# A change to a kernel

A Trainium2 kernel in Tile for eight cores. Each change is traced through the code before it is run; then its result is given, and at the end why.

## The inputs

From the reference program:

~~~python
D_MODEL = 1024
BATCH = 1
SEQ = 1024
DEPTH = 1
HEAD_DIM = 64
N_HEADS_DIL = 8
N_HEADS_SB = 8
D_DIL = N_HEADS_DIL * HEAD_DIM
D_SB = N_HEADS_SB * HEAD_DIM
D_MIX = D_DIL + D_SB
DILATION_PATTERNS = ((128, 1), (512, 4), (2048, 16))
SB_BLOCK = 128
N_GROUPS = 4
EXPERTS_PER_GROUP = 8
N_EXPERTS = N_GROUPS * EXPERTS_PER_GROUP
TOP_K = 2
D_FF_EXPERT = D_MODEL // 2
MOE_BLOCK = 128
NORM_EPS = 1e-6
kernel_name = "hymba_dilated_stickbreak_hmoe_block"
_drawn_inputs = setup_float32
def setup_float32(seed: int = 0) -> dict:
    key = jax.random.key(0)
    ks = jax.random.split(key, 16)
    d = D_MODEL
    def nrm(k, shape, std):
        return jax.random.normal(k, shape, jnp.float32) * std
    return {
        "x": nrm(ks[0], (BATCH, SEQ, d), 1.0),
        "c": nrm(ks[1], (BATCH, d), 1.0),
        "w_ada": nrm(ks[2], (DEPTH, d, 6 * d), 0.5 * d ** -0.5),
        "b_ada": nrm(ks[3], (DEPTH, 6 * d), 0.02),
        "g_mix": 1.0 + nrm(ks[4], (DEPTH, d), 0.02),
        "w_in": nrm(ks[5], (DEPTH, d, 3 * D_MIX), d ** -0.5),
        "g_dil_out": 1.0 + nrm(ks[6], (DEPTH, D_DIL), 0.02),
        "g_sb_out": 1.0 + nrm(ks[7], (DEPTH, D_SB), 0.02),
        "w_out": nrm(ks[8], (DEPTH, D_MIX, d), D_MIX ** -0.5),
        "g_ffn": 1.0 + nrm(ks[9], (DEPTH, d), 0.02),
        "w_group": nrm(ks[10], (DEPTH, d, N_GROUPS), d ** -0.5),
        "w_expert": nrm(ks[11], (DEPTH, d, N_EXPERTS), d ** -0.5),
        "w_gate": nrm(ks[12], (DEPTH, N_EXPERTS, d, D_FF_EXPERT), d ** -0.5),
        "w_up": nrm(ks[13], (DEPTH, N_EXPERTS, d, D_FF_EXPERT), d ** -0.5),
        "w_down": nrm(ks[14], (DEPTH, N_EXPERTS, D_FF_EXPERT, d), D_FF_EXPERT ** -0.5),
        "g_final": 1.0 + nrm(ks[15], (d,), 0.02),
    }
def setup_float32(seed=0):
    import zlib
    import numpy as np
    out = dict(_drawn_inputs(seed))
    spreads = {}
    factors = {'g_mix': 6.093, 'g_dil_out': 8.0, 'g_sb_out': 8.0, 'g_ffn': 6.319, 'g_final': 2.863}
    for name, (base, spread) in spreads.items():
        noise = np.random.default_rng([zlib.crc32(name.encode()), seed]).standard_normal(out[name].shape)
        drawn = base * np.exp(spread * noise) if base else spread * noise
        out[name] = __import__('jax').numpy.asarray(drawn.astype(out[name].dtype))
    for name, factor in factors.items():
        out[name] = (out[name] * factor).astype(out[name].dtype)
    return out
def setup_inputs():
    return {k: jnp.asarray(v).astype(jnp.bfloat16) for k, v in setup_float32(0).items()}
~~~

## The kernel

This version passes the check below. Parts that the changes do not touch are left out, as marked.

~~~python
import math
import ml_dtypes
import numpy as np
import concourse.bass as bass
from concourse import mybir
from concourse.libnrt import CoreAddress, get_dma_mask_from_physical
from concourse.replica_groups import logical_to_physical_core_id
DT = mybir.dt
F32, F32R, BF16, FP16, I32 = DT.float32, DT.float32r, DT.bfloat16, DT.float16, DT.int32
ACTF = mybir.ActivationFunctionType
ALU = mybir.AluOpType
AX = mybir.AxisListType
# ... lines 13 to 33 left out
def _tables():
# ... lines 35 to 44 left out
    ident = np.eye(128)
# ... lines 46 to 49 left out
    c16 = np.concatenate([np.ascontiguousarray(t).view(np.uint16) for t in parts], axis=1)
# ... lines 51 to 66 left out
def kernel(tc, ins, outs):
# ... lines 68 to 75 left out
    pid = nc.sync.partition_id()
    h_dram = nc.dram_tensor("h_all", [1024, 1024], BF16)
    y_dram = nc.dram_tensor("y_all", [1152, 1024], BF16)
    with tc.sbuf_pool(name="keep", bufs=1) as kp, tc.psum_pool(name="ps", bufs=1) as ps:
        pj = tc.alloc_tile_pool(name="pj", bufs=4, space=bass.MemoryType.PSUM)
        def wide(name="wide"):
            return pz.tile([128, 1024], F32, name=name, tag="wide")
        def bank(name, tag="acc", dt=F32):
            return ps.tile([128, 2048 // (4 if dt in (F32, F32R) else 2)], dt, name=name, tag=tag, bufs=2 if tag == "tp" else 1)
        def rsqrt(y, ms, t):
            nc.vector.tensor_scalar(t.bitcast(I32), ms.bitcast(I32), 1, None, op0=ALU.logical_shift_right)
            nc.vector.tensor_scalar(y.bitcast(I32), t.bitcast(I32), -1.0, 1597463007.0, op0=ALU.mult, op1=ALU.add)
            for _ in range(3):
                nc.vector.tensor_mul(t, y, y)
                nc.vector.scalar_tensor_tensor(t, t, -0.5, ms, op0=ALU.mult, op1=ALU.mult)
                nc.vector.scalar_tensor_tensor(y, t, 1.5, y, op0=ALU.add, op1=ALU.mult)
        def inv_rms(pool, name, ss, n, width):
            ms = pool.tile([128, width], F32, name=name + "_ms")
            t = pool.tile([128, width], F32, name=name + "_t")
            y = pool.tile([128, width], F32, name=name)
            nc.vector.tensor_scalar(ms[:], ss, 1.0 / n, EPS, op0=ALU.mult, op1=ALU.add)
            rsqrt(y[:], ms[:], t[:])
            return y
        def keep_warm(dst, src, n):
            for _ in range(n):
                nc.tensor.matmul(dst[:, 0:512], ident[:], src, start=True, stop=True)
        def load_expert(pool, e, after=None):
            wg = pool.tile([128, 8, 512], BF16, name=f"wg{e}")
            if after is not None:
                nc.gpsimd.tensor_copy(wg[0 : after.shape[0], 0, 0:1], after)
            wu = pool.tile([128, 8, 512], BF16, name=f"wu{e}")
            wd = pool.tile([128, 4, 1024], BF16, name=f"wd{e}")
            nc.sync.dma_start(out=wg[:], in_=ins["w_gate"][0, e].rearrange("(t p) f -> p t f", p=128))
            nc.sync.dma_start(out=wu[:], in_=ins["w_up"][0, e].rearrange("(t p) f -> p t f", p=128))
            nc.sync.dma_start(out=wd[:], in_=ins["w_down"][0, e].rearrange("(t p) f -> p t f", p=128))
            return wg, wu, wd
        ident = kp.tile([128, 128], BF16, name="ident")
        c16 = kp.tile([128, c16_np.shape[1]], BF16, name="c16")
        c32 = kp.tile([128, 129], F32, name="c32")
        mask = c16[:, 0:1024].bitcast(FP16)
        sbmask = c16[:, 1024:1152].bitcast(FP16)
        ident_a = c16[:, 1152:1280].bitcast(FP16)
        upper = c16[:, 1280:1408]
        slots = c16[:, 1408:1536]
        ident32 = c32[:, 0:128]
        spare = c32[:, 128:129]
        ones32 = kp.tile([128, 64], F32, name="ones32")
        nc.vector.memset(ones32[:], 1.0)
        ones16 = kp.tile([128, 128], BF16, name="ones16")
        nc.vector.memset(ones16[:], 1.0)
        ident_r = kp.tile([128, 128], F32R, name="ident_r")
# ... lines 127 to 139 stand in the diff
        sel16 = kp.tile([32, 4], BF16, name="sel16")
        gfin = kp.tile([128, 1024], BF16, name="gfin")
        wrs = kp.tile([128, 8, 36], F32, name="wrs")
# ... lines 143 to 149 stand in the diff
        qb = {"s": qa["s"], "d": qk.tile([128, 1024], BF16, name="qb_d")}
# ... lines 151 to 161 stand in the diff
            row = lambda name, p: ins[name][0, :].rearrange("(t p) -> t p", p=p)
            xs = s0.tile([128, 8, 1024], BF16, name="xs")
            x_src = ins["x"][0].rearrange("(t p) d -> p t d", p=128)
            b6 = s0.tile([6, 128], BF16, name="b6")
            nc.sync.dma_start(out=v4[0:8, :], in_=row("c", 128))
            nc.scalar.dma_start(out=ident[:], in_=id_d[:, :])
            nc.sync.dma_start(out=wa[:, 0:4, :], in_=wa_src[:, 0:4, :])
            nc.sync.dma_start(out=b6[:], in_=row("b_ada", 128))
            nc.scalar.dma_start(out=wa[:, 4:8, :], in_=wa_src[:, 4:8, :])
            nc.sync.dma_start(out=c32[:], in_=c32_d[:, 0:129])
            shifts = s0.tile([128, 256], F32, name="shifts")
            step, carry = shifts[:, 0:128], shifts[:, 128:256]
            nc.sync.dma_start(out=v4[8:16, :], in_=row("g_mix", 128))
            nc.sync.dma_start(out=xs[:, 0:4, :], in_=x_src[:, 0:4, :])
            w = s0.tile([128, 8, 6, 64], BF16, name="w")
            for j, off in enumerate((1536, 2048, 0, 512, 1024, 2560)):
                nc.sync.dma_start(out=w[:, :, j, :], in_=ins["w_in"][0, :, bass.ds(pid * 64 + off, 64)].rearrange("(t p) e -> p t e", p=128))
# ... lines 179 to 183 left out
            ss = s0.tile([128, 8], F32, name="ss")
            junk = s0.tile([128, 1024], BF16, name="junk")
            def turn(t):
                xp = bank("xp", "tp", BF16)
                for k in range(8):
                    nc.tensor.transpose(xp[:, 128 * k : 128 * k + 128], xs[:, t, 128 * k : 128 * k + 128], ident[:])
# ... lines 190 to 192 left out
            vps = bank("vps", "op", BF16)
            nc.tensor.transpose(vps[:, 0:8], v4[0:8, :], ident[0:8, 0:8])
            nc.vector.tensor_copy(vT[:, 0:8], vps[:, 0:8])
            ce = s0.tile([128, 8], F32, name="ce")
            nc.scalar.activation(ce[:], vT[:, 0:8], ACTF.Tanh, scale=0.5)
            nc.vector.tensor_scalar(ce[:], ce[:], 0.5, 0.5, op0=ALU.mult, op1=ALU.add)
            nc.vector.tensor_mul(ce[:], ce[:], vT[:, 0:8])
            chl = s0.tile([128, 8, 2], BF16, name="chl")
            nc.vector.tensor_copy(chl[:, :, 0], ce[:])
            nc.vector.tensor_sub(chl[:, :, 1], ce[:], chl[:, :, 0])
            mps = bank("mps")
# ... lines 204 to 206 left out
            mine = s0.tile([128, 6], F32, name="mine")
            mview = mps[:, 0:12].rearrange("p (b k) -> p b k", k=2)
            msum = s0.tile([128, 6], F32, name="msum")
            nc.vector.tensor_copy(msum[:], mview[:, :, 0])
            nc.vector.tensor_add(mine[:], mview[:, :, 1], msum[:])
            m6 = bank("m6", "op")
            nc.tensor.transpose(m6[0:6, 0:128], mine[:], ident32)
            mrow = s0.tile([6, 128], F32, name="mrow")
            nc.vector.tensor_add(mrow[:], m6[0:6, 0:128], b6[:])
            mall = s0.tile([6, 8, 128], F32, name="mall")
            with tc.collective(replica_groups=GROUPS, shared_outs=[mall[:]], sems=1) as cc:
                (recv,) = cc.sems
                inc = cc.remote_dma_broadcast_einops(mall[:], mrow[:], remote_sem=recv, repeat="R p f -> S p R f")
                cc.wait_inc(recv, inc, acquire=[mall[:]])
            nc.gpsimd.tensor_copy(xs[0:6, 4, 0:1], mrow[:, 0:1])
            nc.sync.dma_start(out=xs[:, 4:8, :], in_=x_src[:, 4:8, :])
            nc.vector.tensor_copy(ident_r[:], ident32)
            vps1 = bank("vps1", "acc", BF16)
            nc.tensor.transpose(vps1[:, 0:16], v4[0:16, :], ident[0:16, 0:16])
            nc.vector.tensor_copy(vT[:, 8:16], vps1[:, 8:16])
# ... lines 227 to 247 stand in the diff
            keep_warm(q00, xs[:, 0, 0:512], 3)
            mtp = bank("mtp", "op")
            for r in range(8):
                nc.tensor.transpose(mtp[:, 6 * r : 6 * r + 6], mall[:, r, :], ident32[0:6, 0:6])
            nc.vector.tensor_copy(modT[:], mtp[:, 0:48])
            s_mix = s0.tile([128, 8], F32, name="s_mix")
            nc.vector.scalar_tensor_tensor(s_mix[:], modT[:, 8:16], 1.0, vT[:, 8:16], op0=ALU.add, op1=ALU.mult)
# ... lines 255 to 257 left out
            shl = s0.tile([128, 8, 2], BF16, name="shl")
# ... lines 259 to 264 left out
            half = s0.tile([128, 1], F32, name="half")
            nc.gpsimd.memset(half[:], 1.0)
            nc.gpsimd.memset(half[0:64, :], 0.125)
        def norms(hf):
            tt = slice(4 * hf, 4 * hf + 4)
            ms = s0.tile([128, 4], F32, name="ms", tag="ms", bufs=2)
            t = s0.tile([128, 4], F32, name="mt", tag="mt", bufs=2)
            y = rstd[:, tt]
            nc.vector.tensor_scalar(ms[:], ss[:, tt], 1.0 / 1024, EPS, op0=ALU.mult, op1=ALU.add)
            yield nc.vector.tensor_scalar(t[:].bitcast(I32), ms[:].bitcast(I32), 1, None, op0=ALU.logical_shift_right)
            yield nc.vector.tensor_scalar(y.bitcast(I32), t[:].bitcast(I32), -1.0, 1597463007.0, op0=ALU.mult, op1=ALU.add)
            for _ in range(3):
                yield nc.vector.tensor_mul(t[:], y, y)
                yield nc.vector.scalar_tensor_tensor(t[:], t[:], -0.5, ms[:], op0=ALU.mult, op1=ALU.mult)
                yield nc.vector.scalar_tensor_tensor(y, t[:], 1.5, y, op0=ALU.add, op1=ALU.mult)
        def contract(g, hf, qp, only=None):
            for t in range(8) if only is None else (only,):
                for k, ww in enumerate((wh, wl)):
                    nc.tensor.matmul(qp, ww[:, t, 128 * g : 128 * g + 128], xT[:, t, 512 * hf : 512 * hf + 512], start=t == 0 and k == 0, stop=t == 7 and k == 1)
        def evict(g, h, hf, qp):
            sl = slice(512 * hf, 512 * hf + 512)
            f = pr1.tile([128, 512], F32, name="qkf", tag="qkf", bufs=2)
            nc.vector.tensor_mul(f[:], qp, rbc[:, sl])
            lo, hi = slice(0, 64), slice(64, 128)
# ... lines 289 to 358 left out
        for t in range(8):
            nc.scalar.activation(wh[:, t, :], wflat[:, t, :], ACTF.Copy, scale=s_mix[:, t : t + 1])
            nc.vector.scalar_tensor_tensor(wl[:, t, :], wflat[:, t, :], s_mix[:, t : t + 1], wh[:, t, :], op0=ALU.mult, op1=ALU.subtract)
# ... lines 362 to 364 left out
            for g, qp in enumerate((q00, q10)):
# ... lines 366 to 368 left out
        for t in range(4, 8):
            nc.scalar.activation(junk[:], xs[:, t, :], ACTF.Square, accum_out=ss[:, t : t + 1])
# ... lines 371 to 376 left out
        vp0 = one("vp0")
# ... lines 378 to 384 left out
        q01, q11 = one("q01"), one("q11")
# ... lines 386 to 389 left out
        vp1 = one("vp1")
# ... lines 391 to 394 left out
        contract(1, 1, q11[:])
        steps(0)
        steps(1)
        ends()
        evict(1, "d", 1, q11[:])
# ... lines 400 to 413 stand in the diff
        state = {}
        def scores(head, i):
            n = 128 * (i + 1)
            z = wide("z")
            q = slice(128 * i, 128 * i + 128)
            for a in range(0, n, 512):
                b = min(a + 512, n)
                last = b == n
                nc.tensor.matmul(z[:, a:b], qa[head][:, q], ka[head][:, a:b], start=True, stop=False)
                nc.tensor.matmul(z[:, a:b], qb[head][:, q], kb[head][:, a:b], start=False, stop=head == "s" and not last)
                if head == "d":
# ... lines 425 to 428 left out
            state["z", head, i] = z
        def peak(i):
            nm = at.tile([128, 1], F32, name="nm", tag="nm", bufs=4)
            nc.vector.tensor_reduce(nm[:], state["z", "d", i][:, 0 : 128 * (i + 1)], AX.X, ALU.max, negate=True)
            state["m", i] = nm
        def soften(i):
            n = 128 * (i + 1)
            z = state.pop(("z", "d", i))
            wt = at.tile([128, 1024], F32R, name="wt", tag="wt", bufs=3)
            nm = state.pop(("m", i))
            nc.scalar.activation(wt[:, 0:n], z[:, 0:n], ACTF.Exp, bias=nm[:], accum_out=den[:, i : i + 1])
            state["w", "d", i] = wt
        def remain(i):
            n = 128 * (i + 1)
            z = state.pop(("z", "s", i))
            kpt = at.tile([128, 1024], F32, name="kpt", tag="kpt", bufs=2)
            nc.scalar.activation(kpt[:, 0:n], z[:, 0:n], ACTF.Tanh, scale=-0.5)
            nc.gpsimd.tensor_scalar(kpt[:, 0:n], kpt[:, 0:n], 0.5, 0.5, op0=ALU.mult, op1=ALU.add)
            state["k", i] = kpt
        def sticks(i):
            n = 128 * (i + 1)
            kpt = state.pop(("k", i))
            wt = at.tile([128, 1024], F32R, name="wt", tag="wt", bufs=3)
            nc.vector.tensor_tensor_scan(wt[:, 0:n][:, ::-1], kpt[:, 0:n][:, ::-1], kpt[:, 0:n][:, ::-1], 1.0, ALU.mult, ALU.min)
            state["w", "s", i] = wt
        def flip(head, i):
            wt = state.pop(("w", head, i))
            pT = at.tile([128, 8, 128], F32R, name="pT", tag="pT", bufs=3)
            for k0 in range(0, i + 1, 4):
                kn = min(4, i + 1 - k0)
                tp = bank("tp", "tp")
                for k in range(kn):
                    nc.tensor.matmul(tp[:, 128 * k : 128 * k + 128], wt[:, 128 * (k0 + k) : 128 * (k0 + k) + 128], ident_r[:], start=True, stop=True)
                src = tp[:, 0 : 128 * kn].rearrange("p (k q) -> p k q", k=kn)
                if head == "d" and k0 == 0:
                    nc.vector.tensor_copy(pT[:, k0 : k0 + kn, :], src)
                else:
                    nc.scalar.copy(pT[:, k0 : k0 + kn, :], src)
            state["p", head, i] = pT
        def values(head, i, grp):
            pT = state.pop(("p", head, i))
            i0, m = min(grp), len(grp)
            if i == grp[0]:
                state["op", head] = bank("op_" + head, "op" if head == "d" else "acc")
            op = state["op", head]
            c = 128 * (i - i0)
            for j in range(i + 1):
                nc.tensor.matmul(op[:, c : c + 128], vv[head][:, j, :], pT[:, j, :], start=j == 0, stop=j == i)
# ... lines 477 to 517 stand in the diff
                nc.vector.tensor_copy(ghl[:, g, :, 0], modT[:, c0 : c0 + 8])
                nc.vector.tensor_sub(ghl[:, g, :, 1], modT[:, c0 : c0 + 8], ghl[:, g, :, 0])
            for g, dst in enumerate((gate_mix, gate_ffn)):
                for hf in range(2):
                    gp = bank("gp", "op" if hf else "acc")
                    for t in range(4):
                        for k in range(2):
                            nc.tensor.matmul(gp[:, 128 * t : 128 * t + 128], ghl[:, g, 4 * hf + t, k : k + 1].to_broadcast([128, 128]), ident[:], start=k == 0, stop=k == 1)
                    nc.scalar.copy(dst[:, 512 * hf : 512 * hf + 512], gp[:])
                    if hf:
                        yield
            nc.vector.scalar_tensor_tensor(s_ffn[:], modT[:, 32:40], 1.0, vT[:, 16:24], op0=ALU.add, op1=ALU.mult)
            nc.vector.tensor_mul(wrs[:], wr[:], s_ffn[:].unsqueeze(2).to_broadcast([128, 8, 36]))
            lbp = bank("lbp", "op")
            for t in range(8):
# ... lines 533 to 560 stand in the diff
        lead = 1
        s_at = lambda c: c if 0 <= c < 8 else None
        d_at = lambda c: 7 + lead - c if lead <= c < 8 + lead else None
        manual = tc.manual_schedule(engines={mybir.EngineType.PE, mybir.EngineType.DVE, mybir.EngineType.Activation})
        manual.__enter__()
# ... lines 566 to 572 stand in the diff
            if s_at(c - 1) is not None:
                flip("s", s_at(c - 1))
            if d_at(c) is not None:
                soften(d_at(c))
            if s_at(c + 1) is not None:
                scores("s", s_at(c + 1))
                remain(s_at(c + 1))
            if c < 2:
                for _ in range(2 if c else 1):
                    next(gates, None)
            if s_at(c) is not None:
                sticks(s_at(c))
            if d_at(c - 1) is not None:
# ... lines 586 to 621 stand in the diff
            for k in range(4):
                nc.tensor.transpose(tp[:, 128 * k : 128 * k + 128], x1[:, 512 * hf + 128 * k : 512 * hf + 128 * k + 128], ident32)
            nc.scalar.copy(x1T[:, 4 * hf : 4 * hf + 4, :], tp[:].rearrange("p (k q) -> p k q", k=4))
        ss2s = mo.tile([128, 1], F32, name="ss2s")
        nc.vector.tensor_add(ss2s[:], ss2[:, 0:1], ss2[:, 1:2])
        r2 = inv_rms(mo, "r2", ss2s[:], 1024, 1)
        lp = bank("lp")
# ... lines 629 to 631 left out
        nc.vector.scalar_tensor_tensor(lg[:], lp[:, 0:36], r2[:], lb[:], op0=ALU.mult, op1=ALU.add)
        gm = mo.tile([128, 1], F32, name="gm")
        nc.vector.tensor_reduce(gm[:], lg[:, 0:4], AX.X, ALU.max)
# ... lines 635 to 637 left out
        nc.vector.tensor_scalar(ngm[:], gm[:], -1.0, None, op0=ALU.mult)
        nc.scalar.activation(ge[:], lg[:, 0:4], ACTF.Exp, bias=ngm[:], accum_out=gs[:])
        pen = mo.tile([128, 4], F32, name="pen")
        nc.vector.tensor_scalar(pen[:], lg[:, 0:4], gm[:], -1e30, op0=ALU.is_lt, op1=ALU.mult)
        le = mo.tile([128, 32], F32, name="le")
        nc.vector.tensor_tensor(le[:].rearrange("p (g e) -> p g e", g=4), lg[:, 4:36].rearrange("p (g e) -> p g e", g=4), pen[:].unsqueeze(2).to_broadcast([128, 4, 8]), ALU.add)
# ... lines 644 to 646 left out
        nc.vector.tensor_scalar(nm1[:], top[:, 0:1], -1.0, None, op0=ALU.mult)
        e2 = mo.tile([128, 1], F32, name="e2")
        nc.scalar.activation(e2[:], top[:, 1:2], ACTF.Exp, bias=nm1[:])
        ee = mo.tile([128, 32], F32, name="ee")
        nc.scalar.activation(ee[:], le[:], ACTF.Exp, bias=nm1[:])
        den = mo.tile([128, 1], F32, name="den")
        nc.vector.scalar_tensor_tensor(den[:], e2[:], 1.0, gs[:], op0=ALU.add, op1=ALU.mult)
        nc.vector.reciprocal(den[:], den[:])
        wt32 = mo.tile([128, 32], F32, name="wt32")
        nc.vector.scalar_tensor_tensor(wt32[:], le[:], top[:, 1:2], ee[:], op0=ALU.is_ge, op1=ALU.mult)
        nc.vector.tensor_scalar(wt32[:], wt32[:], den[:], None, op0=ALU.mult)
        wtp = bank("wtp", "op")
# ... lines 659 to 663 left out
        nc.scalar.activation(warm[:], wt32[0:1, 0:1], ACTF.Silu)
        with tc.collective(replica_groups=GROUPS, shared_outs=[wta[:]], sems=1) as cc:
            (recv,) = cc.sems
            inc = cc.remote_dma_broadcast_einops(wta[:].rearrange("p r k f -> p r (k f)"), wtm[:].rearrange("p k f -> p (k f)"), remote_sem=recv, repeat="R p f -> S p R f")
            cc.wait_inc(recv, inc, acquire=[wta[:]])
        xn = mo.tile([128, 1024], BF16, name="xn")
        nc.vector.tensor_copy(xn[0:32, 0:1], wtm[:, 1, 0:1])
        nc.vector.tensor_scalar(xn[:], x1[:], r2[:], None, op0=ALU.mult)
        with tc.collective(replica_groups=GROUPS, shared_outs=[h_dram[:, :]], sems=1) as cc:
# ... lines 673 to 678 stand in the diff
        manual = tc.manual_schedule(engines={mybir.EngineType.DVE})
        manual.__enter__()
        wp = bank("wp")
        for c in range(8):
            for k in range(2):
# ... lines 684 to 688 left out
        nc.vector.tensor_scalar(off[:], wv[:, :, 0, :], 0.0, 4096.0, op0=ALU.is_le, op1=ALU.mult)
        nc.vector.tensor_copy(info[:, :, :, 3:5].rearrange("p c e k -> p c k e"), wv)
        pp = bank("pp", "op")
        nc.tensor.matmul(pp[:, 0:32], upper, mk16[:].rearrange("p c e -> p (c e)"), start=True, stop=False)
        for c in range(7):
            nc.tensor.matmul(pp[:, 4 * c + 4 : 32], ones16[:], mk16[:, c, :].unsqueeze(1).to_broadcast([128, 7 - c, 4]), start=False, stop=c == 6)
# ... lines 695 to 700 left out
        def run_round(pool, most):
            for e in range(4):
                ph = pool.tile([128, 8, 128], BF16, name="ph", tag="ph", bufs=min(most, 2))
                nc.vector.tensor_tensor(ph[:], slots.unsqueeze(1).to_broadcast([128, 8, 128]), posb[:, :, e].unsqueeze(2).to_broadcast([128, 8, 128]), ALU.is_equal)
                ip = bank("ip", "op")
                for c in range(8):
                    nc.tensor.matmul(ip[:, 0:5], ph[:, c, :], info[:, c, e, :], start=c == 0, stop=c == 7)
                src_row = pool.tile([128, 1], I32, name="src_row", tag="src_row", bufs=min(most, 4))
                iraw = pool.tile([128, 5], F32, name="iraw", tag="iraw", bufs=min(most, 4))
                nc.vector.tensor_copy(iraw[:], ip[:, 0:5])
                nc.vector.scalar_tensor_tensor(src_row[:], iraw[:, 1:2], 128.0, iraw[:, 0:1], op0=ALU.mult, op1=ALU.add)
                row = pool.tile([128, 1], F32, name="row", tag="row", bufs=min(most, 4))
                nc.vector.scalar_tensor_tensor(row[:], iraw[:, 1:2], 128.0, iraw[:, 0:1], op0=ALU.mult, op1=ALU.add)
                pad = pool.tile([128, 1], F32, name="pad", tag="pad", bufs=min(most, 4))
                nc.vector.scalar_tensor_tensor(pad[:], iraw[:, 2:3], spare, spare, op0=ALU.mult, op1=ALU.subtract)
                dst_row = pool.tile([128, 1], I32, name="dst_row", tag="dst_row", bufs=min(most, 4))
                nc.vector.tensor_sub(dst_row[:], row[:], pad[:])
                wslot = pool.tile([128, 1], F32, name="wslot", tag="wslot", bufs=min(most, 4))
                nc.vector.tensor_add(wslot[:], iraw[:, 3:4], iraw[:, 4:5])
                yield e, src_row, dst_row, wslot
        def block(pool, most, e, src_row, dst_row, wslot):
            if True:
                xg = pool.tile([128, 1024], BF16, name="xg", tag="xg", bufs=min(most, 4))
                nc.gpsimd.indirect_dma_start(out=xg[:], out_offset=None, in_=h_dram[:, :], in_offset=bass.IndirectOffsetOnAxis(ap=src_row[:], axis=0))
                xgp = bank("xgp", "tp", BF16)
                for k in range(8):
                    nc.tensor.transpose(xgp[:, 128 * k : 128 * k + 128], xg[:, 128 * k : 128 * k + 128], ident[:])
                xgT = pool.tile([128, 8, 128], BF16, name="xgT", tag="xgT", bufs=min(most, 2))
                for k in range(8):
                    src = xgp[:, 128 * k : 128 * k + 128]
                    if k % 2:
                        nc.scalar.activation(xgT[:, k, :], src, ACTF.Identity, scale=s_ffn[:, k : k + 1], bias=modT[:, 24 + k : 25 + k])
# ... lines 733 to 752 stand in the diff
                        nc.scalar.activation(y[:, sl], yw[:], ACTF.Copy, scale=wslot[:])
                    else:
# ... lines 755 to 761 stand in the diff
        eps = mo.tile([128, 1], F32, name="eps")
        nc.vector.memset(eps[:], EPS)
        root = mo.tile([128, 1], F32, name="root")
        nc.scalar.activation(root[0:1, :], y_last[0:1, 0:1], ACTF.Square)
        nc.scalar.activation(root[0:1, :], root[0:1, :], ACTF.Sqrt)
        nc.vector.tensor_sub(posf, pp[:, 0:32], off[:].rearrange("p c e -> p (c e)"))
        cmax = mo.tile([128, 1], F32, name="cmax")
        nc.vector.tensor_reduce(cmax[:], pp[:, 64:68], AX.X, ALU.max)
        nc.vector.tensor_scalar(cmax[:], cmax[:], 1.0 / CAP, -1.0 / CAP - 0.5 + 0.5 / CAP, op0=ALU.mult, op1=ALU.add)
        nc.vector.tensor_scalar(cmax[:], cmax[:], 0.0, None, op0=ALU.max)
        extra = kp.tile([1, 1], I32, name="extra")
        nc.vector.tensor_copy(extra[:], cmax[0:1, :])
        n_extra = nc.values_load(extra[0:1, 0:1], min_val=0, max_val=1024 // CAP)
        with tc.If(n_extra > 0):
            with tc.For_i(0, n_extra, 1):
                nc.vector.tensor_scalar(posf, posf, -float(CAP), None, op0=ALU.add)
                nc.vector.tensor_copy(posb[:], pos[:])
                with tc.sbuf_pool(name="again", bufs=1) as again:
                    for slot in run_round(again, 1):
# ... lines 781 to 787 stand in the diff
                src = y_dram[0:1024, 512 * hf : 512 * hf + 512].rearrange("(s p) f -> p s f", p=128)
                incs.append(cc.remote_dma_broadcast_einops(t[:], src, remote_sem=cc.sems[hf], rearrange="R p S f -> S p R f"))
# ... lines 790 to 795 stand in the diff
            sl = slice(512 * hf, 512 * hf + 512)
            for r in range(8):
# ... lines 798 to 813 stand in the diff
            for arm in tc.SwitchCoreId([mybir.EngineType.Pool, mybir.EngineType.SP], n=128):
                rank = arm.logical % 8
                phys = lambda r: logical_to_physical_core_id(arm.logical - rank + r, arm.node_id_4)
                mask_to_0 = lambda r: get_dma_mask_from_physical(phys(r), phys(0))
                cols = [slice(512 * hf, 512 * hf + 512) for hf in range(2)]
                if rank:
                    to = CoreAddress.from_physical(phys(0))
                    for t, sl, sem in zip(every, cols, cc.sems):
                        cc.remote_dma(t[:, rank, :], fin[:, sl], remote_sem=sem, pid=to.pnc, routing_id=to.rid, dma_engine_mask=mask_to_0(rank))
                else:
                    nc.sync.dma_start(out=rows[:, 0, :], in_=fin[:])
                    cc.wait_entry_barrier(synchronizes=[t[:] for t in every])
                    arrivals = sum(bin(mask_to_0(r)).count("1") for r in range(1, 8))
                    for t, sl, sem in zip(every, cols, cc.sems):
                        cc.wait_inc(sem, arrivals, acquire=[t[:]])
                        for r, n in ((1, 3), (4, 4)):
                            nc.sync.dma_start(out=rows[:, r : r + n, sl], in_=t[:, r : r + n, :])
        mo.release()
        ex.release()
        pz.release()
~~~

## The check

Each version is built for the chip and then run in the instruction-level simulator with its race detector on. The run must end, and the outputs must be finite and agree with the reference within bounds. A version can fail by a data race, a semaphore race, a deadlock, NaN or inf, wrong values, a read of memory that it has not written, or a refusal by the build. The simulator fills memory that was never written with NaN and refuses most reads of bytes that still belong to an earlier tile. Tile gives a tile its slot at its first write; tiles of one tag take their slots in the order in which the code first writes them, while other ready work may be reordered; a deadlock over slots is found when the kernel is built. The race detector takes semaphore waits and drains, with what follows from them, as order. Queue order serves between TensorE's matmuls and transposes, except in the row-tile case below; on another engine it does not order a compute instruction's write after an earlier compute instruction's read, whatever the distance. It also counts as data races, when nothing orders them, two engines on one PSUM bank and 32-partition quadrant, reads included; two matmuls from different row tiles of one tiling mode into one bank and quadrant; and two Pool instructions in which different Q7 cores both read or both write the same 16 partitions, the cores being counted from each operand's start partition. A wait on an engine's compute instruction covers its earlier compute instructions. Most reads of SBUF or PSUM bytes last written under another tensor's name are refused, padding included.

## Change 1, to the kernel above

~~~diff
--- before.py
+++ after.py
@@ -127,13 +127,14 @@
         ones_r = kp.tile([64, 2], F32R, name="ones_r")
         nc.vector.tensor_copy(ones_r[:], ones32[0:64, 0:2])
         modT = kp.tile([128, 48], F32, name="modT")
-        vT = kp.tile([128, 40], F32, name="vT")
+        vT = kp.tile([128, 24], F32, name="vT")
         s_ffn = kp.tile([128, 8], F32, name="s_ffn")
         gate_mix = kp.tile([128, 1024], F32, name="gate_mix")
         gate_ffn = kp.tile([128, 1024], BF16, name="gate_ffn")
         x_own = kp.tile([128, 1024], BF16, name="x_own")
         xs1 = kp.tile([128, 1024], F32, name="xs1")
-        w_out = kp.tile([128, 8, 1024], BF16, name="w_out")
+        gains = kp.tile([64, 2], F32, name="gains")
+        gains16 = kp.tile([64, 2], BF16, name="gains16")
         wr = kp.tile([128, 8, 36], BF16, name="wr")
         sel = kp.tile([32, 4], F32, name="sel")
         info = kp.tile([128, 8, 4, 5], BF16, name="info")
@@ -143,7 +144,8 @@
         lb = kp.tile([128, 36], F32, name="lb")
         wta = kp.tile([32, 8, 2, 128], BF16, name="wta")
         qk = tc.alloc_tile_pool(name="qkv", bufs=1, reuse_waits="tile")
-        o_mine = {h: qk.tile([64, 8, 128], F32, name=f"o_{h}") for h in "sd"}
+        pay = {h: qk.tile([128, 8, 130], BF16, name=f"pay_{h}") for h in "sd"}
+        got = {h: qk.tile([128, 8, 130], BF16, name=f"got_{h}") for h in "sd"}
         qa = {h: qk.tile([128, 1024], BF16, name=f"qa_{h}", tag=f"qa_{h}") for h in "sd"}
         ka = {h: qk.tile([128, 1024], BF16, name=f"ka_{h}", tag=f"ka_{h}") for h in "sd"}
         kb = {h: qk.tile([128, 1024], BF16, name=f"kb_{h}", tag=f"kb_{h}") for h in "sd"}
@@ -151,11 +153,10 @@
         vs = qk.tile([128, 8, 128], F32R, name="vs", tag="vs")
         vd = qk.tile([128, 8, 128], F32R, name="vd")
         vv = {"s": vs, "d": vd}
-        oa_d = qk.tile([64, 8, 128], F32, name="oa_d")
         pr1 = tc.alloc_tile_pool(name="proj", bufs=1, side="right")
         s0 = tc.alloc_tile_pool(name="st0", bufs=1)
         if True:
-            v4 = s0.tile([40, 128], BF16, name="v4")
+            v4 = s0.tile([24, 128], BF16, name="v4")
             nc.vector.memset(v4[:], 0.0)
             wa = s0.tile([128, 8, 768], BF16, name="wa")
             wa_src = ins["w_ada"][0].rearrange("(t p) f -> p t f", p=128)
@@ -227,21 +228,20 @@
             for t in range(4):
                 turn(t)
                 nc.scalar.activation(junk[:], xs[:, t, :], ACTF.Square, accum_out=ss[:, t : t + 1])
-            nc.gpsimd.tensor_copy(w_out[0:6, 0, 0:1], mall[:, 0, 0:1])
+            nc.gpsimd.tensor_copy(c16[0:6, 0:1], mall[:, 0, 0:1])
             nc.sync.dma_start(out=c16[:], in_=c16_d[:, :])
             nc.sync.dma_start(out=shifts[:], in_=c32_d[:, 129:385])
             nc.sync.dma_start(out=kb["d"][64:66, :], in_=alibi_d[bass.ds(pid, 1), :, :].rearrange("o r k -> (o r) k"))
             nc.sync.dma_start(out=v4[16:24, :], in_=row("g_ffn", 128))
-            nc.sync.dma_start(out=v4[24:32, 0:64], in_=row("g_dil_out", 64))
-            nc.sync.dma_start(out=v4[32:40, 0:64], in_=row("g_sb_out", 64))
-            nc.sync.dma_start(out=w_out[:], in_=ins["w_out"][0].rearrange("(j p) d -> p j d", p=128))
+            for k, name in enumerate(("g_dil_out", "g_sb_out")):
+                nc.sync.dma_start(out=gains16[:, k : k + 1], in_=ins[name][0, bass.ds(pid * 64, 64)].rearrange("(p o) -> p o", o=1))
             nc.sync.dma_start(out=x_own[:], in_=ins["x"][0, bass.ds(pid * 128, 128), :])
             nc.sync.dma_start(out=wr[:, :, 0:4], in_=ins["w_group"][0].rearrange("(t p) g -> p t g", p=128))
             nc.sync.dma_start(out=wr[:, :, 4:36], in_=ins["w_expert"][0].rearrange("(t p) g -> p t g", p=128))
-            experts = [load_expert(kp, 0), load_expert(kp, 1)]
             nc.sync.dma_start(out=sel[:], in_=sel_d[bass.ds(pid, 1), :, :].rearrange("o r k -> (o r) k"))
             tok = s0.tile([128, 8, 4, 3], BF16, name="tok")
             nc.sync.dma_start(out=tok[:], in_=tok_d[:, :, :, :])
+            experts = [load_expert(kp, 0), load_expert(kp, 1)]
             nc.sync.dma_start(out=gfin[:], in_=ins["g_final"][:].unsqueeze(0).to_broadcast([128, 1024]))
             one = lambda name: pj.tile([128, 512], F32, name=name, tag="one", bufs=4)
             q00, q10 = one("q00"), one("q10")
@@ -400,14 +400,15 @@
         nc.gpsimd.tensor_copy(info[:, :, :, 0:3], tok[:])
         nc.gpsimd.tensor_copy(sel16[:], sel[:])
         vps2 = bank("vps2", "acc", BF16)
-        nc.tensor.transpose(vps2[:, 0:40], v4[:], ident[0:40, 0:40])
-        nc.vector.tensor_copy(vT[:, 16:40], vps2[:, 16:40])
+        nc.tensor.transpose(vps2[:, 0:24], v4[:], ident[0:24, 0:24])
+        nc.vector.tensor_copy(vT[:, 16:24], vps2[:, 16:24])
+        nc.gpsimd.tensor_copy(gains[:], gains16[:])
         s0.release()
         manual.__exit__(None, None, None)
         pj.release()
         pz = tc.alloc_tile_pool(name="pz", bufs=2, space=bass.MemoryType.PSUM)
         at = tc.alloc_tile_pool(name="att", bufs=1, reuse_waits="tile")
-        zero16 = at.tile([128, 1024], BF16, name="zero16", tag="otmp", bufs=2)
+        zero16 = at.tile([128, 1024], BF16, name="zero16", tag="otmp", bufs=3)
         nc.gpsimd.memset(zero16[:], 0.0)
         nc.sync.dma_start(out=y_dram[:, :].rearrange("(t p) d -> p t d", p=128), in_=zero16[:].unsqueeze(1).to_broadcast([128, 9, 1024]))
         den = at.tile([128, 8], F32, name="den_d")
@@ -477,41 +478,48 @@
             if i != grp[-1]:
                 return
             n = 128 * m
-            dst = o_mine[head][:, i0 : i0 + m, :].rearrange("p s q -> p (s q)")
-            tmp = at.tile([64, 512], F32, name="otmp", tag="otmp", bufs=2)
+            tmp = at.tile([64, 512], F32, name="otmp", tag="otmp", bufs=3)
+            o = at.tile([64, 512], F32, name="o", tag="otmp", bufs=3)
             if head == "d":
                 nc.scalar.copy(tmp[:, 0:n], op[64:128, 0:n])
                 rd = bank("rd", "tp")
                 for k in range(m):
                     nc.tensor.matmul(rd[0:64, 128 * k : 128 * k + 128], den[:, i0 + k : i0 + k + 1].to_broadcast([128, 64]), ident32, start=True, stop=True)
                 nc.vector.tensor_add(tmp[:, 0:n], op[0:64, 0:n], tmp[:, 0:n])
-                nc.vector.tensor_mul(dst, rd[0:64, 0:n], tmp[:, 0:n])
+                nc.vector.tensor_mul(o[:, 0:n], rd[0:64, 0:n], tmp[:, 0:n])
             else:
                 for k in range(m):
                     sl = slice(128 * k, 128 * k + 128)
                     nc.scalar.activation(tmp[:, sl], op[64:128, sl], ACTF.Identity, bias=vlast[:, i0 + k : i0 + k + 1])
-                nc.vector.tensor_add(dst, op[0:64, 0:n], tmp[:, 0:n])
+                nc.vector.tensor_add(o[:, 0:n], op[0:64, 0:n], tmp[:, 0:n])
+            sq = at.tile([64, 512], F32R, name="osq", tag="otmp", bufs=3)
+            nc.gpsimd.tensor_mul(sq[:, 0:n], o[:, 0:n], o[:, 0:n])
+            gain = gains[:, 0:1] if head == "d" else gains[:, 1:2]
+            hi, lo = (pay[head][64 * k : 64 * k + 64, i0 : i0 + m, 0:128] for k in range(2))
+            ov = o[:, 0:n].rearrange("p (s q) -> p s q", q=128)
+            nc.scalar.activation(hi, ov, ACTF.Copy, scale=gain)
+            nc.vector.scalar_tensor_tensor(lo, ov, gain, hi, op0=ALU.mult, op1=ALU.subtract)
+            state["sq", head] = (i0, m, sq)
+        def squares(head):
+            if ("sq", head) not in state:
+                return
+            i0, m, sq = state.pop(("sq", head))
+            sp = bank("sp", "tp")
+            for k in range(m):
+                nc.tensor.matmul(sp[:, 2 * k : 2 * k + 2], sq[:, 128 * k : 128 * k + 128], ones_r[:], start=True, stop=True)
+            nc.vector.tensor_copy(pay[head][:, i0 : i0 + m, 128:130].bitcast(F32), sp[:, 0 : 2 * m].rearrange("p (m k) -> p m k", k=2)[:, :, 0:1])
         def exchange(dst, src):
             with tc.collective(replica_groups=GROUPS, shared_outs=[dst], sems=1) as cc:
                 (recv,) = cc.sems
                 inc = cc.remote_dma_broadcast_einops(dst, src, remote_sem=recv, rearrange="R p S f -> S p R f")
                 cc.wait_inc(recv, inc, acquire=[dst])
-        def mix_operands(oa, sq, og, oh, ol, g0):
-            nc.scalar.activation(sq[:], oa[:], ACTF.Square)
-            gain = lambda o: vT[0:64, g0 + o : g0 + 8 : 2].unsqueeze(2).to_broadcast([64, 4, 128])
-            nc.vector.tensor_mul(og[0:64], oa[:, 0:8:2, :], gain(0))
-            nc.vector.tensor_mul(og[64:128], oa[:, 1:8:2, :], gain(1))
-            nc.scalar.copy(oh[:], og[:])
-            nc.vector.tensor_sub(ol[:], og[:], oh[:])
-        def mix_scale(name, pool, sq, tag):
-            sp = bank("sp", tag)
-            for r in range(8):
-                nc.tensor.matmul(sp[:, 0:2], sq[:, r, :], ones_r[:], start=r == 0, stop=r == 7)
-            return inv_rms(pool, name, sp[:, 0:1], 512, 1)
-        def project_out(dst, oh, ol, j0, sl):
-            for k, oo in enumerate((oh, ol)):
-                for j in range(4):
-                    nc.tensor.matmul(dst, oo[:, j, :], w_out[:, j0 + j, sl], start=k == 0 and j == 0, stop=k == 1 and j == 3)
+        def mix_scale(name, pool, head):
+            ss = pool.tile([128, 1], F32, name=name + "_ss")
+            nc.vector.tensor_reduce(ss[:], got[head][:, :, 128:130].bitcast(F32), AX.XY, ALU.add)
+            return inv_rms(pool, name, ss[:], 512, 1)
+        def project_out(dst, head, sl):
+            for j in range(8):
+                nc.tensor.matmul(dst, got[head][:, j, 0:128], w_out[:, (8 if head == "s" else 0) + j, sl], start=j == 0, stop=j == 7)
         def gate_rows():
             ghl = at.tile([128, 3, 8, 2], BF16, name="ghl")
             for g, c0 in enumerate((16, 40, 24)):
@@ -533,28 +541,24 @@
                 for k in range(2):
                     nc.tensor.matmul(lbp[:, 0:36], ghl[:, 2, t, k : k + 1].to_broadcast([128, 128]), wr[:, t, :], start=t == 0 and k == 0, stop=t == 7 and k == 1)
             nc.vector.tensor_copy(lb[:], lbp[:, 0:36])
-        def after_s():
-            oa_s = qk.tile([64, 8, 128], F32, name="oa_s", tag="vs")
-            exchange(oa_s[:], o_mine["s"][:])
-            state["oa_s"] = oa_s
         def stickbreak_half():
-            sq_s = at.tile([64, 8, 128], F32R, name="sq_s", tag="kpt", bufs=2)
-            og_s = qk.tile([128, 4, 128], F32, name="og_s", tag="qa_s")
-            oh_s = qk.tile([128, 4, 128], BF16, name="oh_s", tag="ka_s")
-            ol_s = qk.tile([128, 4, 128], BF16, name="ol_s", tag="kb_s")
-            mix_operands(state["oa_s"], sq_s, og_s, oh_s, ol_s, 32)
-            rs_s = mix_scale("rs_s", at, sq_s, "tp")
+            rs_s = mix_scale("rs_s", at, "s")
             for hf in range(2):
                 sl = slice(512 * hf, 512 * hf + 512)
                 ys_p = bank("ys_p", "tp")
-                project_out(ys_p[:], oh_s, ol_s, 4, sl)
+                project_out(ys_p[:], "s", sl)
                 nc.vector.scalar_tensor_tensor(xs1[:, sl], ys_p[:], rs_s[:], gate_mix[:, sl], op0=ALU.mult, op1=ALU.mult)
                 nc.vector.tensor_add(xs1[:, sl], xs1[:, sl], x_own[:, sl])
         def prefetch():
             ex = tc.alloc_tile_pool(name="ex", bufs=1, side="right", reuse_waits="tile")
-            for e in (2, 3):
-                experts.append(load_expert(ex, e))
-            return ex
+            wo = tc.alloc_tile_pool(name="wo", bufs=1, side="right", reuse_waits="tile")
+            w_out = wo.tile([128, 16, 1024], BF16, name="w_out")
+            for k in range(2):
+                nc.sync.dma_start(out=w_out[64 * k : 64 * k + 64], in_=ins["w_out"][0].rearrange("(h p) d -> p h d", p=64))
+            experts.append(load_expert(ex, 2))
+            wg3 = ex.tile([128, 8, 512], BF16, name="wg3")
+            nc.sync.dma_start(out=wg3[:], in_=ins["w_gate"][0, 3].rearrange("(t p) f -> p t f", p=128))
+            return ex, wo, w_out, wg3
         gates = gate_rows()
         groups = {"s": ([0, 1, 2, 3], [4, 5, 6, 7]), "d": ([7, 6, 5, 4], [3, 2], [1, 0])}
         group = {(h, i): g for h in "sd" for g in groups[h] for i in g}
@@ -566,7 +570,7 @@
         scores("s", 0)
         remain(0)
         pr1.release()
-        ex = prefetch()
+        ex, wo, w_out, wg3 = prefetch()
         for c in range(8 + lead + 1):
             if d_at(c) is not None:
                 peak(d_at(c))
@@ -586,36 +590,36 @@
                 values("d", d_at(c - 1), group["d", d_at(c - 1)])
             if s_at(c - 1) is not None:
                 values("s", s_at(c - 1), group["s", s_at(c - 1)])
-            if s_at(c - 1) == 7:
-                after_s()
             if d_at(c) is not None:
                 flip("d", d_at(c))
+            squares("s")
+            if s_at(c - 1) == 7:
+                exchange(got["s"][:], pay["s"][:])
             if d_at(c + 1) is not None:
                 scores("d", d_at(c + 1))
+            squares("d")
             if d_at(c) is not None:
                 nc.vector.reciprocal(den[:, d_at(c) : d_at(c) + 1], den[:, d_at(c) : d_at(c) + 1])
-        exchange(oa_d[:], o_mine["d"][:])
+        exchange(got["d"][:], pay["d"][:])
         stickbreak_half()
         manual.__exit__(None, None, None)
         at.release()
+        pz.release()
+        pz = tc.alloc_tile_pool(name="pone", bufs=4, space=bass.MemoryType.PSUM)
+        one = lambda name: pz.tile([128, 512], F32, name=name, tag="one", bufs=4)
         mo = tc.alloc_tile_pool(name="cst", bufs=1, reuse_waits="tile")
-        sq_d = mo.tile([64, 8, 128], F32R, name="sq_d")
-        og_d = mo.tile([128, 4, 128], F32, name="og_d")
-        oh_d = mo.tile([128, 4, 128], BF16, name="oh_d")
-        ol_d = mo.tile([128, 4, 128], BF16, name="ol_d")
-        mix_operands(oa_d, sq_d, og_d, oh_d, ol_d, 24)
         x1 = xs1
         xt = mo.tile([128, 512], F32, name="xt", bufs=2)
         ss2 = mo.tile([128, 2], F32, name="ss2")
         junk2 = mo.tile([128, 512], F32, name="junk2", bufs=2)
         x1T = mo.tile([128, 8, 128], F32, name="x1T")
-        yp1 = wide("yp1")
+        yp1 = [one("yp1"), one("yp1")]
+        rs_d = mix_scale("rs_d", mo, "d")
+        keep_warm(yp1[0], w_out[:, 0, 0:512], 8)
         for hf in range(2):
             sl = slice(512 * hf, 512 * hf + 512)
-            project_out(yp1[:, sl], oh_d, ol_d, 0, sl)
-            if hf == 0:
-                rs_d = mix_scale("rs_d", mo, sq_d, "op")
-            nc.vector.scalar_tensor_tensor(xt[:], yp1[:, sl], rs_d[:], gate_mix[:, sl], op0=ALU.mult, op1=ALU.mult)
+            project_out(yp1[hf][:], "d", sl)
+            nc.vector.scalar_tensor_tensor(xt[:], yp1[hf][:], rs_d[:], gate_mix[:, sl], op0=ALU.mult, op1=ALU.mult)
             nc.vector.tensor_add(x1[:, sl], xt[:], xs1[:, sl])
             nc.scalar.activation(junk2[:], x1[:, sl], ACTF.Square, accum_out=ss2[:, hf : hf + 1])
             tp = bank("tp", "tp")
@@ -673,6 +677,7 @@
             (recv,) = cc.sems
             inc = cc.remote_dma_broadcast_einops(h_dram[:, :], xn[:], remote_sem=recv, repeat="R p f -> S (R p) f")
             cc.wait_inc(recv, inc, acquire=[h_dram[:, :]])
+        wo.release()
         mo.release()
         qk.release()
         mo = tc.alloc_tile_pool(name="moe", bufs=1, reuse_waits="tile")
@@ -733,20 +738,19 @@
                     else:
                         nc.vector.tensor_scalar(xgT[:, k, :], src, s_ffn[:, k : k + 1], modT[:, 24 + k : 25 + k], op0=ALU.mult, op1=ALU.add)
                 wg, wu, wd = experts[e]
-                gu = wide("gu")
-                for m, ww in enumerate((wg, wu)):
+                gu = [one("gate"), one("up")]
+                for pt, ww in zip(gu, (wg, wu)):
                     for f in range(4):
-                        o = 512 * m + 128 * f
                         for k in range(8):
-                            nc.tensor.matmul(gu[:, o : o + 128], ww[:, k, 128 * f : 128 * f + 128], xgT[:, k, :], start=k == 0, stop=k == 7)
+                            nc.tensor.matmul(pt[:, 128 * f : 128 * f + 128], ww[:, k, 128 * f : 128 * f + 128], xgT[:, k, :], start=k == 0, stop=k == 7)
                 sg = pool.tile([128, 512], F32, name="sg", tag="sg", bufs=min(most, 2))
-                nc.scalar.activation(sg[:], gu[:, 0:512], ACTF.Silu)
+                nc.scalar.activation(sg[:], gu[0][:], ACTF.Silu)
                 hT = pool.tile([128, 4, 128], BF16, name="hT", tag="hT", bufs=min(most, 2))
-                nc.vector.tensor_mul(hT[:].rearrange("p f s -> p (f s)"), gu[:, 512:1024], sg[:])
+                nc.vector.tensor_mul(hT[:].rearrange("p f s -> p (f s)"), gu[1][:], sg[:])
                 y = pool.tile([128, 1024], BF16, name="y", tag="y", bufs=min(most, 2))
                 for hf in range(2):
                     sl = slice(512 * hf, 512 * hf + 512)
-                    yw = bank("yw", "acc")
+                    yw = bank("yw", "op" if hf else "acc")
                     for f in range(4):
                         nc.tensor.matmul(yw[:], hT[:, f, :], wd[:, f, sl], start=f == 0, stop=f == 3)
                     if hf:
@@ -755,7 +759,17 @@
                         nc.vector.tensor_scalar(y[:, sl], yw[:], wslot[:], None, op0=ALU.mult)
                 nc.gpsimd.indirect_dma_start(out=y_dram[:, :], out_offset=bass.IndirectOffsetOnAxis(ap=dst_row[:], axis=0), in_=y[:], in_offset=None, compute_op=ALU.add)
                 return y
-        for n, slot in enumerate(list(run_round(mo, 4))):
+        def load_last(slot):
+            wu3 = mo.tile([128, 8, 512], BF16, name="wu3")
+            wd3 = mo.tile([128, 4, 1024], BF16, name="wd3")
+            nc.vector.tensor_copy(wu3[:, 0, 0:1], slot[1][:])
+            nc.vector.tensor_copy(wd3[:, 0, 0:1], slot[1][:])
+            nc.sync.dma_start(out=wu3[:], in_=ins["w_up"][0, 3].rearrange("(t p) f -> p t f", p=128))
+            nc.sync.dma_start(out=wd3[:], in_=ins["w_down"][0, 3].rearrange("(t p) f -> p t f", p=128))
+            experts.append((wg3, wu3, wd3))
+        all_slots = list(run_round(mo, 4))
+        load_last(all_slots[3])
+        for n, slot in enumerate(all_slots):
             if n == 0:
                 manual.__exit__(None, None, None)
             y_last = block(mo, 4, *slot)
@@ -781,7 +795,7 @@
                         block(again, 1, *slot)
         halves = [mo.tile([128, 8, 512], BF16, name=f"yall{hf}", tag=f"big{hf}") for hf in range(2)]
         total = [bank("total0", "acc"), bank("total1", "op")]
-        keep_warm(total[0], x_own[:, 0:512], 24)
+        keep_warm(total[0], x_own[:, 0:512], 16)
         with tc.collective(replica_groups=GROUPS, shared_outs=[t[:] for t in halves], shared_ins=[y_dram[:, :]], sems=2) as cc:
             incs = []
             for hf, t in enumerate(halves):
@@ -790,6 +804,7 @@
             cc.wait_inc(cc.sems[0], incs[0], acquire=[halves[0][:]])
             cc.wait_inc(cc.sems[1], incs[1], acquire=[halves[1][:]], acquire_for_writing=[y_dram[:, :]])
         x2 = mo.tile([128, 1024], F32, name="x2")
+        x2g = mo.tile([128, 1024], F32, name="x2g")
         ss3 = mo.tile([128, 2], F32, name="ss3")
         sq3 = mo.tile([128, 512], BF16, name="sq3")
         for hf in range(2):
@@ -798,16 +813,16 @@
                 nc.tensor.matmul(total[hf][:], ident[:], halves[hf][:, r, :], start=r == 0, stop=r == 7)
             nc.vector.tensor_mul(x2[:, sl], total[hf][:], gate_ffn[:, sl])
             nc.vector.tensor_add(x2[:, sl], x2[:, sl], x1[:, sl])
-            nc.scalar.activation(sq3[:], x2[:, sl], ACTF.Square, accum_out=ss3[:, hf : hf + 1])
-            (nc.vector if hf else nc.gpsimd).tensor_mul(x2[:, sl], x2[:, sl], gfin[:, sl])
+            nc.gpsimd.tensor_mul(x2g[:, sl], x2[:, sl], gfin[:, sl])
+            nc.vector.scalar_tensor_tensor(sq3[:], x2[:, sl], 1.0, x2[:, sl], op0=ALU.mult, op1=ALU.mult, accum_out=ss3[:, hf : hf + 1])
         ss3s = mo.tile([128, 1], F32, name="ss3s")
         r3 = mo.tile([128, 1], F32, name="r3")
         nc.vector.tensor_add(ss3s[:], ss3[:, 0:1], ss3[:, 1:2])
         nc.scalar.activation(root[:], ss3s[:], ACTF.Sqrt, scale=1.0 / 1024, bias=eps[:])
         nc.vector.reciprocal(r3[:], root[:])
         fin = mo.tile([128, 1024], BF16, name="fin")
-        nc.vector.tensor_scalar(fin[:, 0:512], x2[:, 0:512], r3[:], None, op0=ALU.mult)
-        nc.scalar.activation(fin[:, 512:1024], x2[:, 512:1024], ACTF.Copy, scale=r3[:])
+        nc.vector.tensor_scalar(fin[:, 0:512], x2g[:, 0:512], r3[:], None, op0=ALU.mult)
+        nc.scalar.activation(fin[:, 512:1024], x2g[:, 512:1024], ACTF.Copy, scale=r3[:])
         every = [mo.tile([128, 8, 512], BF16, name=f"every{hf}", tag=f"big{hf}") for hf in range(2)]
         rows = outs[0][0].rearrange("(r p) f -> p r f", p=128)
         with tc.collective(replica_groups=GROUPS, shared_outs=[t[:] for t in every], sems=2) as cc:
~~~

### Trace

1. Hunks in order.
 - `vT` and `v4` shrink to 24. `w_out` leaves `kp`; `gains` and `gains16` [64,2] enter.
 - `o_mine` and `oa_d` give way to `pay` and `got`, [128,8,130] BF16 per head kind.
 - The Pool gate writes `c16[0:6,0:1]`. Gains are loaded per core, and the expert loads move after `tok`.
 - The `vps2` transpose is cut to 24 columns. Tag `otmp` gets 3 slots.
 - `values` ends by writing hi/lo halves and `sq`. `squares`, `mix_scale` and `project_out` are new or rewritten, and `after_s` and `mix_operands` go.
 - `prefetch` loads `w_out`, expert 2 and `wg3` into right pools `ex` and `wo`.
 - The loop calls `squares`. `pz` is released and remade as four single banks.
 - `wo.release()`, gate/up banks, `yw` on tag `op`, `load_last`, `x2g`, and the `ss3` accumulation on VectorE.

2. `v4` and `vT`. Rows 0:8, 8:16 and 16:24 are loaded, and `v4` is memset first. The transpose `vps2[:, 0:24]` with `ident[0:24, 0:24]` agrees in shape. The printed readers use `vT[:, 0:24]` only.

3. The c16 gate. Could the one-column write spoil the table? `nc.gpsimd.tensor_copy(c16[0:6, 0:1], ...)` precedes `dma_start(out=c16[:], ...)`, which overwrites all of it. Tile orders that write after write, and `mall` is read after `cc.wait_inc`.

4. Gains. `ins[name][0, bass.ds(pid * 64, 64)]` is 64 values, viewed as [64,1], into column k of `gains16`. Both columns are filled before the Pool copy to `gains`. Core pid computes head pid, since its `w_in` columns start at `pid * 64 + off`. The gain matches the head.

5. Slots of `otmp`. All four names take 2048 bytes per partition. Could `sq` of one head hold a slot that the other head needs before its `squares` call?
 - The s groups end at i=3 and i=7. `values("s", c-1)` puts them at c=4 and c=8.
 - d index is 9-c in `values`, so the ends i=4, 2, 0 fall at c=5, 7, 9.
 - No cycle has both ends. At c=4, tmp, o and sq are written by ACT, DVE and Pool. `squares("s")` reads `sq` in that same trip, so all three slots are free by c=5.
 - `zero16` holds a slot only until its DMA. With tmp and o in the other two, `sq` takes the first slot to come free: tmp's after the add, or `zero16`'s.
 No cycle of waits forms.

6. PSUM tag `tp`, two slots, under the manual order of PE, DVE and ACT. At c=5 PE writes the tiles of `flip("s", 4)`, then `rd`, then the tile of `flip("d", 3)`, later `sp`. Each earlier tile's copy out stands earlier in code order on DVE or ACT. `sp` needs `sq`, from Pool, from `o`, from DVE, all issued earlier. Thus `sp` waits only backwards. Its matmuls have K=64 from partition 0 throughout, so a single row tile writes the bank, each with `start=True` and `stop=True`. Clearing earlier has_written bits harms nothing, because nothing accumulates afterwards.

7. The payload bytes. Row size is 260 bytes and the F32 field starts at byte 256, so it is 4-byte aligned.
 - `hi` fills partitions 0-63, `lo` fills 64-127, columns 0:128.
 - `squares` fills 128:130 on all 128 partitions. A group of m gives `sp` columns 0, 2, ..., matching [128,m,1].
 - Groups cover i=0..7 for both kinds. The last s `squares` runs in c=8 before `exchange(got["s"][:], pay["s"][:])`; the last d one runs in c=9 before the d exchange.
 No byte of `pay` goes unwritten.

8. Operand rules. `lo` has `ov`, `gain` and `hi` as SBUF inputs, all starting at partition 0; only the output starts at 64. The quadrant hazard which the Trainium skill describes for two SBUF tensor inputs does not arise. Pool's `sq` reads SBUF only. `sq` is written as F32R, which the matmul with `ones_r` takes.

9. Arithmetic. `"R p S f -> S p R f"` puts head R's rows for token block S at `got[:, R, :]` on core S. `project_out` contracts 128 partitions: hi and lo of head j against `w_out[:, j]`. Its source `"(h p) d -> p h d"` with p=64 is loaded into both partition halves, giving (hi+lo)·W. Heads 0-7 are dilated and 8-15 stick-breaking, as the `8 if head == "s"` offset says. Squares lack the gain, as RMS requires, and the sum over 8 heads of 64 is divided by 512. The values agree.

10. Are the FP32 bits in a BF16 tile a NaN danger? Their low half may have a NaN pattern as BF16. Compute reads use `.bitcast(F32)` or only 0:128; only the DMA moves the pair as BF16, without a cast. Whether a move is inspected for NaN is not shown, so this remains a small risk.

11. Space while attention runs. `kp` loses 16384 bytes for `w_out`; `qk` loses 12288 and gains 8320; `otmp` gains 2048. The right side goes from 48 KiB to 32 + 32 KiB, which is 16384 more. The net is about 1.8 KiB less. In the MoE phase `wo` is gone, `ex` is 16 KiB smaller, `mo` gains 16 KiB plus 4 KiB of `x2g`, and `kp` is 16 KiB smaller. Release order on the right is `wo`, then `ex`.

12. PSUM pools. Old `pz` is two slots of two banks; the new one is four slots of one. With acc, op and two tp the total is 8. `wide` has no printed use after the release. `block` sees the rebound `one`. `keep_warm(yp1[0], ...)` fills the bank, then `start=True` at j=0 overwrites it.

13. `yw` on tag `op`. `pp` was made with that tag and the name is read after the blocks; does `yw` take its bank? `ip` takes the one `op` slot after `pp` already, with DVE in code order and `iraw` reading `ip` first. A live `pp` there would block even the kernel before the change, which passes, so the bank cannot be held through these lines. `yw` comes after every `ip` in the main rounds, and in `again` the pair alternates with each earlier reader in front.

14. `load_last`. DVE writes column 0 of `wu3` and `wd3` from `src_row`, and the DMAs then overwrite the tiles. `experts` becomes 0, 1, 2, 3 before block 3. `src_row` has 4 slots, and nothing on DVE before it needs these weights.

15. The tail. Pool writes `x2g` while DVE reads `x2`: two readers of it, no conflict. `fin` reads `x2g`, written in both halves. `scalar_tensor_tensor(..., accum_out=ss3[:, hf : hf + 1])` has an F32 accumulator and BF16 `sq3`. The Trainium skill says an accumulator output is a second instruction on VectorE, but does not say which operation folds it. A sum is needed; this is the least certain line.

16. Weighing. No certain fault was found. The riskiest new access is the exchange of `pay`, closed by `squares("s")` and `squares("d")` standing before each exchange and filling columns 128:130. The remaining doubts are the accumulator's operation and the mixed bits in DMA. The forecast is a pass.

Verdict before the run: it passes the check (chance of passing: 73 in 100).

### Result

The version produced NaN or inf.

~~~text
concourse.bass_interp.WorkerFailure: Worker process crashed during simulation: 2 (exit code 1), 4 (exit code 1), 5 (exit code 1)
Worker 2 raised bass_rust.NonfiniteError: pay_s_141 has 1 nan elements, 0.006009615384615385%
(The other workers' errors are in this exception's `raised`, and on stderr.)
~~~

## Trying a fix

Step 10 names this fault. In `pay_s_141`, 1 NaN at 0.006009615384615385% means one in 16640 = 128 x 130, one BF16 block sent to a core. A repair must make columns 128:130 finite as BF16; splitting the sum into high and low terms does so for both heads.

~~~diff
--- before.py
+++ after.py
@@ -508,5 +508,7 @@
             for k in range(m):
                 nc.tensor.matmul(sp[:, 2 * k : 2 * k + 2], sq[:, 128 * k : 128 * k + 128], ones_r[:], start=True, stop=True)
-            nc.vector.tensor_copy(pay[head][:, i0 : i0 + m, 128:130].bitcast(F32), sp[:, 0 : 2 * m].rearrange("p (m k) -> p m k", k=2)[:, :, 0:1])
+            total_sq = sp[:, 0 : 2 * m].rearrange("p (m k) -> p m k", k=2)[:, :, 0:1]
+            nc.vector.tensor_copy(pay[head][:, i0 : i0 + m, 128:129], total_sq)
+            nc.vector.tensor_sub(pay[head][:, i0 : i0 + m, 129:130], total_sq, pay[head][:, i0 : i0 + m, 128:129])
         def exchange(dst, src):
             with tc.collective(replica_groups=GROUPS, shared_outs=[dst], sems=1) as cc:
@@ -516,5 +518,5 @@
         def mix_scale(name, pool, head):
             ss = pool.tile([128, 1], F32, name=name + "_ss")
-            nc.vector.tensor_reduce(ss[:], got[head][:, :, 128:130].bitcast(F32), AX.XY, ALU.add)
+            nc.vector.tensor_reduce(ss[:], got[head][:, :, 128:130], AX.XY, ALU.add)
             return inv_rms(pool, name, ss[:], 512, 1)
         def project_out(dst, head, sl):
~~~

Both columns become ordinary finite BF16 numbers, and the existing XY reduction adds high and low parts of all eight heads into F32 `ss`, with error far below the output rounding. Payload size, slots and banks stay the same; VectorE gains one subtraction with a single PSUM input. The main remaining risk is a later fault that the early stop hid, above all the accumulator in the tail. Chance of passing: 82 in 100.

The patched version passed the check.

The run confirms that with two finite BF16 terms per sum the simulation ends and the values agree; it was not run on a chip. The patch only quiets the check: the old payload carried the same sums in valid FP32 bits, and the new one carries them in a form that is also finite as BF16. It gives up the full FP32 sum and costs one subtraction per `squares` call. "A repair must make columns 128:130 finite as BF16" is too strong: the old bits could stay if the transfer read them as 4-byte elements.

## Why change 1 failed

The deciding rule is read from the message: a NaN under the dtype by which a copying broadcast like this exchange reads its source stops the run, even where the program later reads those bytes as FP32. The low half of a finite FP32 number is free mantissa bits, and 254 of 65536 patterns are BF16 NaN.

Before the change `o_mine` was F32 and the squares were taken after the exchange, so no sum was sent.

On a chip the old bytes would arrive unchanged, by the code (not run), and only the checker objects.

The trace in hindsight. Step 10 found the place: "Are the FP32 bits in a BF16 tile a NaN danger?" It then closed with "Whether a move is inspected for NaN is not shown, so this remains a small risk", and step 16 carried it on as a doubt. The frequency was never counted.

Each core makes 128 × 8 = 1024 sums per head kind. With roughly uniform low bits, 1024 × 254 / 65536 gives about 4 NaN patterns per kind per core, over eight cores and two kinds. The only open question was whether a DMA source is inspected, and that made it decisive rather than small.

Step 16 also named the exchange of `pay` as riskiest, but closed it only for unwritten bytes, not for their dtype. The second doubt, step 15's `accum_out=ss3[:, hf : hf + 1]`, stands unchanged in the patched version, which passes.

To carry over. When a change packs FP32 values into a 16-bit tile that a transfer reads under its declared dtype, count how often the low halves form NaN or inf patterns; then send each value as high and low 16-bit terms, or let the transfer read 4-byte elements.
